# Explicit per-load slot schedule for the split weights in the output projection and feed-forward phases, with reshaped first feed-forward steps

A Trainium2 kernel in Tile, reviewed for correctness before it was run.

## The reference

~~~python
import jax, jax.numpy as jnp
from jax import lax
import numpy as np
D_MODEL = 1024
BATCH = 1
SEQ = 128
DEPTH = 1
DEC_BATCH = 1
DEC_SEQ = 512
PAST_LEN = 256
GRID_W = 64
D_MIX = D_MODEL
D_A = D_MIX // 2
D_B = D_MIX - D_A
H_A = 4
H_B = 4
DV_A = D_A // H_A
DK_A = DV_A // 2
DV_B = D_B // H_B
DK_B = DV_B // 2
R_ALPHA = 16
TAU_GLA = 16.0
CONV_K = 3
CHUNK = 64
D_FF = 4 * D_MODEL
EPS = 1e-6
SPLIT_SIZES = (H_A * DK_A, H_A * DK_A, D_A, D_A, 2 * R_ALPHA,
               H_B * DK_B, H_B * DK_B, D_B, D_B, 4 * H_B)
D_IN = sum(SPLIT_SIZES)
kernel_name = "hybrid_gla_mlstm_diffusion_step"
def rmsnorm(x, w):
    x32 = x.astype(jnp.float32)
    y = x32 * lax.rsqrt(jnp.mean(x32 * x32, axis=-1, keepdims=True) + EPS)
    return (y * w.astype(jnp.float32)).astype(x.dtype)
def head_rmsnorm(o, w):
    y = o * lax.rsqrt(jnp.mean(o * o, axis=-1, keepdims=True) + EPS)
    B, T, H, dv = o.shape
    return y.reshape(B, T, H * dv) * w.astype(jnp.float32)
def rev(a):
    return jnp.flip(a, axis=1)
def to_chunks(a):
    B, T, H = a.shape[:3]
    N = T // CHUNK
    if a.ndim == 4:
        return a.reshape(B, N, CHUNK, H, a.shape[-1]).transpose(1, 0, 3, 2, 4)
    return a.reshape(B, N, CHUNK, H).transpose(1, 0, 3, 2)
def from_chunks(o):
    N, B, H, L, d = o.shape
    return o.transpose(1, 0, 3, 2, 4).reshape(B, N * L, H, d)
def grid_dwconv(u, w, rows):
    B, T, C = u.shape
    img = u.reshape(B, rows, T // rows, C)
    out = lax.conv_general_dilated(img, w[:, :, None, :].astype(u.dtype), window_strides=(1, 1), padding='SAME',
                                   dimension_numbers=('NHWC', 'HWIO', 'NHWC'), feature_group_count=C)
    return out.reshape(B, T, C)
def gla_scan(q, k, v, g, S0):
    mask = jnp.tril(jnp.ones((CHUNK, CHUNK), dtype=bool))
    def step(S, inp):
        qc, kc, vc, gc = inp
        b = jnp.cumsum(gc, axis=2)
        diff = jnp.where(mask[:, :, None], b[:, :, :, None, :] - b[:, :, None, :, :], -jnp.inf)
        scores = jnp.einsum('bhtd,bhsd,bhtsd->bhts', qc, kc, jnp.exp(diff))
        o = jnp.einsum('bhts,bhsv->bhtv', scores, vc) + jnp.einsum('bhtd,bhdv->bhtv', qc * jnp.exp(b), S)
        bL = b[:, :, -1]
        S = jnp.exp(bL)[..., None] * S + jnp.einsum('bhsd,bhsv->bhdv', kc * jnp.exp(bL[:, :, None] - b), vc)
        return S, o
    S, o = lax.scan(step, S0.astype(jnp.float32), (to_chunks(q), to_chunks(k), to_chunks(v), to_chunks(g)))
    return from_chunks(o), S
def mlstm_scan(q, k, v, ig, lf, C0, n0, m0):
    mask = jnp.tril(jnp.ones((CHUNK, CHUNK), dtype=bool))
    def step(carry, inp):
        C, n, m = carry
        qc, kc, vc, ic, fc = inp
        F = jnp.cumsum(fc, axis=-1)
        D = jnp.where(mask, F[..., :, None] - F[..., None, :] + ic[..., None, :], -jnp.inf)
        inter = F + m[..., None]
        mt = jnp.maximum(inter, jnp.max(D, axis=-1))
        w_inter = jnp.exp(inter - mt)
        s = jnp.einsum('bhtd,bhsd->bhts', qc, kc) * jnp.exp(D - mt[..., None])
        num = jnp.einsum('bhts,bhsv->bhtv', s, vc) + w_inter[..., None] * jnp.einsum('bhtd,bhdv->bhtv', qc, C)
        den = jnp.sum(s, axis=-1) + w_inter * jnp.einsum('bhtd,bhd->bht', qc, n)
        h = num / jnp.maximum(jnp.abs(den), jnp.exp(-mt))[..., None]
        FL = F[..., -1]
        m_new = mt[..., -1]
        a = jnp.exp(FL + m - m_new)
        wk = jnp.exp(FL[..., None] - F + ic - m_new[..., None])
        C = a[..., None, None] * C + jnp.einsum('bhs,bhsd,bhsv->bhdv', wk, kc, vc)
        n = a[..., None] * n + jnp.einsum('bhs,bhsd->bhd', wk, kc)
        return (C, n, m_new), h
    f32 = jnp.float32
    (C, n, m), h = lax.scan(step, (C0.astype(f32), n0.astype(f32), m0.astype(f32)),
                            (to_chunks(q), to_chunks(k), to_chunks(v), to_chunks(ig), to_chunks(lf)))
    return from_chunks(h), C, n, m
def mixer(h, rows, S_gla, C_m, n_m, m_m, w_in, w_alpha2, b_alpha, b_mgate, conv_w, gnorm_a_w, gnorm_b_w, w_out):
    f32 = jnp.float32
    B, T, _ = h.shape
    z = h @ w_in
    qa, ka, va, ga, ra, qb, kb, vb, ob, gb = jnp.split(z, np.cumsum(SPLIT_SIZES)[:-1].tolist(), axis=-1)
    qa = qa.astype(f32).reshape(B, T, H_A, DK_A) * (DK_A ** -0.5)
    ka = ka.astype(f32).reshape(B, T, H_A, DK_A)
    va = va.astype(f32).reshape(B, T, H_A, DV_A)
    ra = ra.astype(f32).reshape(B, T, 2, R_ALPHA)
    loga = jax.nn.log_sigmoid(jnp.einsum('btzr,zrk->btzk', ra, w_alpha2.astype(f32)) + b_alpha.astype(f32)) / TAU_GLA
    loga = loga.reshape(B, T, 2, H_A, DK_A)
    oa_f, Sa_f = gla_scan(qa, ka, va, loga[:, :, 0], S_gla[:, 0])
    oa_b, Sa_b = gla_scan(rev(qa), rev(ka), rev(va), rev(loga[:, :, 1]), S_gla[:, 1])
    out_a = head_rmsnorm(oa_f + rev(oa_b), gnorm_a_w) * jax.nn.silu(ga.astype(f32))
    qk = jax.nn.silu(grid_dwconv(jnp.concatenate([qb, kb], axis=-1), conv_w, rows)).astype(f32)
    qb, kb = jnp.split(qk, 2, axis=-1)
    qb = qb.reshape(B, T, H_B, DK_B) * (DK_B ** -0.5)
    kb = kb.reshape(B, T, H_B, DK_B)
    vb = vb.astype(f32).reshape(B, T, H_B, DV_B)
    gates = gb.astype(f32).reshape(B, T, 4, H_B) + b_mgate.astype(f32)
    hb_f, C_f, n_f, m_f = mlstm_scan(qb, kb, vb, gates[:, :, 0], jax.nn.log_sigmoid(gates[:, :, 1]),
                                     C_m[:, 0], n_m[:, 0], m_m[:, 0])
    hb_b, C_b, n_b, m_b = mlstm_scan(rev(qb), rev(kb), rev(vb), rev(gates[:, :, 2]),
                                     rev(jax.nn.log_sigmoid(gates[:, :, 3])), C_m[:, 1], n_m[:, 1], m_m[:, 1])
    out_b = head_rmsnorm(hb_f + rev(hb_b), gnorm_b_w) * jax.nn.sigmoid(ob.astype(f32))
    out = jnp.concatenate([out_a, out_b], axis=-1).astype(h.dtype) @ w_out
    new_states = (jnp.stack([Sa_f, Sa_b], axis=1), jnp.stack([C_f, C_b], axis=1),
                  jnp.stack([n_f, n_b], axis=1), jnp.stack([m_f, m_b], axis=1))
    return out, new_states
def block(x, cond, rows, states, w_ada, b_ada, norm1_w, norm2_w, mix_params, w_ff1, w_ff2):
    mod = (jax.nn.silu(cond) @ w_ada + b_ada)[:, None, :]
    sh1, sc1, g1, sh2, sc2, g2 = jnp.split(mod.astype(x.dtype), 6, axis=-1)
    h = rmsnorm(x, norm1_w) * (1 + sc1) + sh1
    y, new_states = mixer(h, rows, *states, *mix_params)
    x = x + g1 * y
    h = rmsnorm(x, norm2_w) * (1 + sc2) + sh2
    x = x + g2 * (jnp.square(jax.nn.relu(h @ w_ff1)) @ w_ff2)
    return x, new_states
def setup_inputs(seed: int = 0) -> dict:
    key = jax.random.key(seed)
    ks = jax.random.split(key, 24)
    f32 = jnp.float32
    def nrm(k, shape, scale):
        return jax.random.normal(k, shape, f32) * scale
    gate_offset = jnp.array([0.0, 3.0, 0.0, 3.0], f32)[None, :, None]
    return {
        "x_prompt": nrm(ks[0], (BATCH, SEQ, D_MODEL), 1.0),
        "x_sample": nrm(ks[1], (DEC_BATCH, DEC_SEQ, D_MODEL), 1.0),
        "c": nrm(ks[2], (DEC_BATCH, D_MODEL), 1.0),
        "state_gla": nrm(ks[3], (DEC_BATCH, DEPTH, 2, H_A, DK_A, DV_A), 0.5),
        "state_mlstm_C": nrm(ks[4], (DEC_BATCH, DEPTH, 2, H_B, DK_B, DV_B), 0.5),
        "state_mlstm_n": jnp.abs(nrm(ks[5], (DEC_BATCH, DEPTH, 2, H_B, DK_B), 0.5)),
        "state_mlstm_m": nrm(ks[6], (DEC_BATCH, DEPTH, 2, H_B), 0.5),
        "c_ctx": nrm(ks[7], (D_MODEL,), 1.0),
        "w_ada": nrm(ks[8], (DEPTH, D_MODEL, 6 * D_MODEL), 0.5 * D_MODEL ** -0.5),
        "b_ada": nrm(ks[9], (DEPTH, 6 * D_MODEL), 0.02),
        "norm1_w": 1.0 + nrm(ks[10], (DEPTH, D_MODEL), 0.02),
        "norm2_w": 1.0 + nrm(ks[11], (DEPTH, D_MODEL), 0.02),
        "w_in": nrm(ks[12], (DEPTH, D_MODEL, D_IN), D_MODEL ** -0.5),
        "w_alpha2": nrm(ks[13], (DEPTH, 2, R_ALPHA, H_A * DK_A), R_ALPHA ** -0.5),
        "b_alpha": nrm(ks[14], (DEPTH, 2, H_A * DK_A), 0.1),
        "b_mgate": gate_offset + nrm(ks[15], (DEPTH, 4, H_B), 0.1),
        "conv_w": nrm(ks[16], (DEPTH, CONV_K, CONV_K, 2 * H_B * DK_B), 1.0 / CONV_K),
        "gnorm_a_w": 1.0 + nrm(ks[17], (DEPTH, D_A), 0.02),
        "gnorm_b_w": 1.0 + nrm(ks[18], (DEPTH, D_B), 0.02),
        "w_out": nrm(ks[19], (DEPTH, D_MIX, D_MODEL), D_MIX ** -0.5),
        "w_ff1": nrm(ks[20], (DEPTH, D_MODEL, D_FF), D_MODEL ** -0.5),
        "w_ff2": nrm(ks[21], (DEPTH, D_FF, D_MODEL), D_FF ** -0.5),
        "final_norm_w": 1.0 + nrm(ks[22], (D_MODEL,), 0.02),
    }
def reference(x_prompt, x_sample, c, state_gla, state_mlstm_C, state_mlstm_n, state_mlstm_m, c_ctx,
              w_ada, b_ada, norm1_w, norm2_w, w_in, w_alpha2, b_alpha, b_mgate, conv_w,
              gnorm_a_w, gnorm_b_w, w_out, w_ff1, w_ff2, final_norm_w):
    f32 = jnp.float32
    Bp = x_prompt.shape[0]
    rows_lat = x_sample.shape[1] // GRID_W
    zero_states = (jnp.zeros((Bp, 2, H_A, DK_A, DV_A), f32), jnp.zeros((Bp, 2, H_B, DK_B, DV_B), f32),
                   jnp.zeros((Bp, 2, H_B, DK_B), f32), jnp.zeros((Bp, 2, H_B), f32))
    xp = x_prompt
    xs = x_sample
    s_gla, s_C, s_n, s_m = [], [], [], []
    for l in range(DEPTH):
        mix_params = (w_in[l], w_alpha2[l], b_alpha[l], b_mgate[l], conv_w[l], gnorm_a_w[l], gnorm_b_w[l], w_out[l])
        xp, ctx_states = block(xp, c_ctx[None, :], 1, zero_states, w_ada[l], b_ada[l], norm1_w[l], norm2_w[l],
                               mix_params, w_ff1[l], w_ff2[l])
        s_gla.append(ctx_states[0]); s_C.append(ctx_states[1]); s_n.append(ctx_states[2]); s_m.append(ctx_states[3])
        cached = (state_gla[:, l], state_mlstm_C[:, l], state_mlstm_n[:, l], state_mlstm_m[:, l])
        xs, _ = block(xs, c, rows_lat, cached, w_ada[l], b_ada[l], norm1_w[l], norm2_w[l],
                      mix_params, w_ff1[l], w_ff2[l])
    y_prompt = rmsnorm(xp, final_norm_w)
    y_sample = rmsnorm(xs, final_norm_w)
    dt = x_prompt.dtype
    new_state_gla = jnp.stack(s_gla, axis=1).astype(dt)
    new_state_mlstm_C = jnp.stack(s_C, axis=1).astype(dt)
    new_state_mlstm_n = jnp.stack(s_n, axis=1).astype(dt)
    new_state_mlstm_m = jnp.stack(s_m, axis=1).astype(dt)
    return (y_prompt, y_sample, new_state_gla, new_state_mlstm_C, new_state_mlstm_n, new_state_mlstm_m)
_drawn_inputs = setup_inputs
def setup_inputs(seed=0):
    import zlib
    import numpy as np
    out = dict(_drawn_inputs(seed))
    spreads = {}
    factors = {'state_gla': 8.0,
     'state_mlstm_C': 8.0,
     'state_mlstm_n': 21.42,
     'state_mlstm_m': 8.0,
     'norm2_w': 6.131,
     'gnorm_a_w': 32.727,
     'gnorm_b_w': 40.258,
     'final_norm_w': 8.044}
    for name, (base, spread) in spreads.items():
        noise = np.random.default_rng([zlib.crc32(name.encode()), seed]).standard_normal(out[name].shape)
        drawn = base * np.exp(spread * noise) if base else spread * noise
        out[name] = __import__('jax').numpy.asarray(drawn.astype(out[name].dtype))
    for name, factor in factors.items():
        out[name] = (out[name] * factor).astype(out[name].dtype)
    return out
~~~

## The kernel before

This version passed the check below.

Parts that the change does not touch are left out, as marked.

~~~python
from contextlib import ExitStack
import numpy as np
import concourse.bacc as bacc
import concourse.bass as bass
import concourse.tile as tile
from concourse import mybir
from concourse._compat import with_exitstack
from concourse.bass_utils import run_bass_kernel_spmd
F32 = mybir.dt.float32
F32R = mybir.dt.float32r
BF16 = mybir.dt.bfloat16
U8 = mybir.dt.uint8
AF = mybir.ActivationFunctionType
ALU = mybir.AluOpType
PSUM = bass.MemoryType.PSUM
P = 128
D = 1024
NT = 5
T = NT * P
KT = D // P
EPS = 1e-6
SPANS = ((0, 384), (384, 640))
CONDS = ((0, 0, P), (1, P, T))
GW = 64
AHEAD = 2
ROWS = 8
NEG = -1.0e30
MAIN_SET = "natural_log_exp_and_others"
CB_COND, CB_N1, CB_N2, CB_BAL, CB_CONV, CB_GN, CB_BIG, CB_BFG, CB_M0, CB_BA, CB_FN, CB_SC, CB_SEL, CB_W = 0, 256, 264, 272, 276, 312, 320, 321, 322, 323, 371, 379, 381, 383
KB_ID, KB_LM, KB_W = 0, 128, 320
def const_blob():
    k = np.zeros((P, KB_W), np.float32)
    k[:, KB_ID:KB_ID + P] = np.eye(P)
    s32 = (np.arange(P) % 32)[:, None]
    t32 = np.arange(32)[None, :]
    for i, m in enumerate((1, 2, 4, 8, 16)):
        k[:, KB_LM + 32 * i:KB_LM + 32 * (i + 1)] = (s32 // (2 * m) == t32 // (2 * m)) & (s32 // m != t32 // m)
    k[:, KB_LM + 160:KB_LM + 192] = s32 == t32
    return k
@with_exitstack
def hybrid_step(ctx: ExitStack, tc: tile.TileContext, I, O):
# ... lines 42 to 47 left out
    dramp = ctx.enter_context(tc.tile_pool(name="dramp", bufs=1, space=bass.MemoryType.DRAM))
    const = ctx.enter_context(tc.tile_pool(name="const", bufs=1))
    hp = ctx.enter_context(tc.tile_pool(name="hp", bufs=1))
    stp = ctx.enter_context(tc.tile_pool(name="stp", bufs=2))
    whp = ctx.enter_context(tc.tile_pool(name="whp", bufs=3))
    wlp = ctx.enter_context(tc.tile_pool(name="wlp", bufs=3))
    sm = ctx.enter_context(tc.tile_pool(name="sm", bufs=4))
    pmx = ExitStack()
    pxx = ExitStack()
    pools = {"pm": pmx.enter_context(tc.tile_pool(name="pm", bufs=3, space=PSUM)),
             "px": pxx.enter_context(tc.tile_pool(name="pxs", bufs=3, space=PSUM, reuse_waits="tile"))}
    def bank(name):
        return pools["pm"].tile([P, 512], F32, tag="mm", name=name)
    def xbank(name):
        return pools["px"].tile([P, 512], F32, tag=pools.get("tag", "mx"), name=name)
    order = mybir.DependencyInfo(mybir.DependencyClass.NoSync, mybir.DependencyReason.DATA)
    tables = {"set": None, "users": []}
    def behind(late, early):
        tc.add_manual_dep(late, early.name, order, reason="issue order")
    def act(out, in_, func, **kw):
        ins = nc.scalar.activation(out, in_, func, **kw)
        if func in (AF.Exp, AF.Ln, AF.Silu, AF.Sigmoid):
            behind(ins.ins, tables["set"])
            tables["users"].append(ins.ins)
        return ins
    def act_set(name):
        ins = nc.scalar.preload_act_table_set(name).ins
        for u in tables["users"]:
            behind(ins, u)
        tables["set"], tables["users"] = ins, []
    def load(out, src):
        tc.keep_in_program_order(nc.sync.dma_start(out=out, in_=src))
    act_set("silu_and_others")
    cb = const.tile([P, CB_W], F32, name="cb")
    kb = const.tile([P, KB_W], F32, name="kb")
    ident = kb[:, KB_ID:KB_ID + P]
    def split_l(dst, src, hi, eng=None):
        return (eng or dve).tensor_tensor(out=dst, in0=src, in1=hi.bitcast(F32), op=ALU.subtract)
    wpools = [(whp, wlp)]
    gcol = [cb[:, CB_GN + k:CB_GN + k + 1] for k in range(KT)]
    todo = [(I["win0"][1][kk], None) for kk in range(2)]
    todo += [(I["win"][0, hf][kk], None) for hf in range(2) for kk in range(2)]
    todo += [(I["winc"][fh][kk], None) for fh in range(2) for kk in range(2)]
    todo += [(I["win"][blk, hf][kk], None) for blk in (1, 2, 3) for hf in range(2) for kk in range(2)]
    todo += [(I["wout"][n, t], gcol[2 * t:2 * t + 2]) for n in range(2) for t in range(4)]
    for f in range(32):
        todo.append((I["wff1"][f], None))
        if f % 4 == 0 and f > 0:
            todo += [(I["wff2"][f - 4 + i], None) for i in range(4)]
    todo += [(I["wff2"][28 + i], None) for i in range(4)]
    ready = []
    def fetch():
        src, scale = todo.pop(0)
        st = stp.tile([P, 1024], F32, tag="st", name="st")
        load(st, src)
        hp_, lp_ = wpools[0]
        wpools.append(wpools.pop(0))
        wh = hp_.tile([P, 1024], F32R, tag="wh", name="wh")
        wl = lp_.tile([P, 1024], F32R, tag="wl", name="wl")
        if scale is None:
            act(wh, st, AF.Copy)
            split_l(wl, st, wh)
        else:
            n = 1024 // len(scale)
            for i, g in enumerate(scale):
                s = slice(n * i, n * (i + 1))
                act(wh[:, s], st[:, s], AF.Copy, scale=g)
                stt(out=wl[:, s], in0=st[:, s], scalar=g, in1=wh[:, s].bitcast(F32),
                    op0=ALU.mult, op1=ALU.subtract)
        ready.append((wh, wl))
    def weights():
        with tc.high_priority():
            while todo and len(ready) <= AHEAD:
                fetch()
        return ready.pop(0)
    def three(out, ah, al, bh, bl, start, stop):
        mm(out, lhsT=ah, rhs=bh, start=start, stop=False)
        mm(out, lhsT=ah, rhs=bl, start=False, stop=False)
        mm(out, lhsT=al, rhs=bh, start=False, stop=stop)
    def rstd(ss, n, width, name):
        v = sm.tile([P, width], F32, tag="rs_v%d" % width, name=name + "_v")
        ts(out=v, in0=ss, scalar1=1.0 / n, scalar2=EPS, op0=ALU.mult, op1=ALU.add)
        r = sm.tile([P, width], F32, tag="rs_r%d" % width, name=name + "_r")
        act(r, v, AF.Ln)
        act(r, r, AF.Exp, scale=-0.5)
        t = sm.tile([P, width], F32, tag="rs_t%d" % width, name=name + "_t")
        tt(out=t, in0=r, in1=r, op=ALU.mult)
# ... lines 135 to 137 left out
    def sum_mm(ps, parts, lo, hi, start=True, stop=True):
        for i, a in enumerate(parts):
            mm(ps[:, 0:hi - lo], lhsT=ones, rhs=a[:, lo:hi], start=start and i == 0, stop=stop and i == len(parts) - 1)
    def rstd_all(ps, r, v, t, lo, hi):
        n = hi - lo
# ... lines 143 to 149 left out
    eps = const.tile([P, 1], F32, name="eps")
    nc.gpsimd.memset(eps, EPS)
    ones = const.tile([P, P], F32, name="ones")
    nc.gpsimd.memset(ones, 1.0)
    twos = const.tile([P, 32], F32, name="twos")
    nc.gpsimd.memset(twos, 2.0)
    wz = const.tile([P, 512], BF16, name="wz")
    nc.gpsimd.memset(wz, 0.0)
    hH = hp.tile([P, KT, T], F32R, name="hH")
    hL = hp.tile([P, KT, T], F32R, name="hL")
    AB = const.tile([P, 6, KT, 2], F32, name="AB")
    SH1, SC1, G1, SH2, SC2, G2 = range(6)
    sc = const.tile([P, KT, 32], F32, name="sc")
    su = ExitStack()
    sup = su.enter_context(tc.tile_pool(name="sup", bufs=1, reuse_waits="tile"))
    wx = sup.tile([P, KT, 48], F32, name="wx")
    xT = sup.tile([P, KT, T], F32, name="xT")
# ... lines 167 to 172 left out
    wal0 = sup.tile([96, 512], F32, name="wal0")
    wal = const.tile([96, 512], F32R, name="wal")
# ... lines 175 to 177 left out
    b1c = const.tile([P, 2, KT], F32, name="b1c")
    for i, g in enumerate((SC1, SC2)):
        ts(out=b1c[:, i, :], in0=cb[:, CB_BA + 8 * g:CB_BA + 8 * g + 8], scalar1=1.0, scalar2=None, op0=ALU.add)
    jks = []
    for k in range(KT):
        jk = sup.tile([P, T], F32, tag="jk", bufs=4, name="jk")
        act(jk, xT[:, k, :], AF.Square)
        jks.append(jk)
        if k % 2 == 1:
            tt(out=jk, in0=jks[k - 1], in1=jk, op=ALU.add)
    r1 = sup.tile([P, T], F32, name="r1")
    v1 = sup.tile([P, T], F32, name="v1")
    sqt = sup.tile([P, T], F32, name="sqt")
    def modulate(src, k):
        tmp = sup.tile([P, T], F32, tag="mt", bufs=2, name="mt")
# ... lines 193 to 226 left out
    def feat_flags(k, f, hf):
        return k == 0 and (hf == 0 or f == 0), k == KT - 1 and (hf == 0 or f == 1)
    wxs = sup.tile([P, KT, 112], F32R, name="wxs")
    nc.gpsimd.memset(wxs.bitcast(F32), 0.0)
    b0 = feat_banks("b0")
    bx = [pools["px"].tile([P, 512], F32, tag="bx%d" % i, bufs=1, name="bx%d" % i) for i in range(2)]
    w0 = []
    def ada_first(k):
        sts = []
        for r in range(2):
            st = sup.tile([P, 1024], F32, tag="sta", bufs=8, name="sta")
            load(st, I["ada0"][k, r])
            sts.append(st)
        if k == 0:
            load(wx, I["winx"])
        if k == 2:
            load(kb, I["consts"])
        if k % 2 == 0:
            q = k // 2
            st0 = sup.tile([P, 512], F32, tag="st0", bufs=2, name="st0")
            s = slice(512 * (q % 2), 512 * (q % 2) + 512)
            load(st0, I["win0"][0, q // 2, :, s])
            if q % 2 == 0:
                w0.append((whp.tile([P, 1024], F32R, tag="wh", name="wh0"),
                           wlp.tile([P, 1024], F32R, tag="wl", name="wl0")))
# ... lines 252 to 257 left out
    def ada_first_cols(k, pa):
        ada_cols(pa, ((SH1, k, 1), (SC1, k, 1)), sup.tile([P, 256], F32, tag="mr", bufs=2, name="mr"))
    def first_mm(k):
        wh0, wl0 = w0[k // 4]
        for i, (w, h) in enumerate(((wh0, hH), (wl0, hH), (wh0, hL))):
            for f in range(2):
                o = (k % 4) * 256 + f * P
                for hf, (lo, hi) in enumerate(SPANS):
                    first, last = feat_flags(k, f, hf)
                    mm(b0[f][hf], lhsT=w[:, o:o + P], rhs=h[:, k, lo:hi], start=first and i == 0, stop=last and i == 2)
    def keep_warm(n):
        for i in range(n):
            mm(bx[0], lhsT=wz[:, 0:P], rhs=wz, start=True, stop=True)
    def extra_mm(k):
        for hf, (lo, hi) in enumerate(SPANS):
            for hl in (0, 1) if k == 0 else (1, 0):
                m = 48 if hl else 112
                mm(bx[hf][0:m, 0:hi - lo], lhsT=wxs[:, k, 0:m], rhs=(hH, hL)[hl][:, k, lo:hi],
                   start=k == 0 and not hl, stop=k == KT - 1 and not hl)
    with tc.manual_schedule(engines={mybir.EngineType.PE}):
        keep_warm(16)
        sps = [xbank("ssq%d" % i) for i in range(2)]
        for k in range(1, KT, 2):
            for hf, (lo, hi) in enumerate(SPANS):
                sum_mm(sps[hf], (jks[k],), lo, hi, k == 1, k == KT - 1)
        for hf, (lo, hi) in enumerate(SPANS):
            rstd_all(sps[hf], r1, v1, sqt, lo, hi)
        pas = {}
# ... lines 286 to 289 left out
        for k in range(2):
            ada_next(k)
            if k == 0:
                act(wxs[:, :, 0:48], wx, AF.Copy)
                split_l(wxs[:, :, 64:112], wx, wxs[:, :, 0:48], nc.gpsimd)
            ada_first_cols(k, pas[k])
        for k in range(KT):
# ... lines 297 to 308 left out
    def evac_qk(pair, p, both=False):
        for f in range(2):
            for hf, (lo, hi) in enumerate(SPANS):
                o, w = zqk[:, p, 1 - f, lo:hi], 0.125 if f == 0 else 1.0
                if both and hf == 1:
                    ts(out=o, in0=pair[f][hf], scalar1=w, scalar2=None, op0=ALU.mult)
                else:
                    act(o, pair[f][hf], AF.Copy, scale=w)
# ... lines 317 to 319 left out
    su.close()
    mix = ctx.enter_context(ExitStack())
    keep_st = ctx.enter_context(ExitStack())
    keep = keep_st.enter_context(tc.tile_pool(name="keep", bufs=1, side="right", reuse_waits="tile"))
    big = mix.enter_context(tc.tile_pool(name="big", bufs=1, reuse_waits="tile"))
    t2p = mix.enter_context(tc.tile_pool(name="t2p", bufs=8, reuse_waits="tile"))
    def t2(name, n=512, dt=F32):
        return t2p.tile([P, n], dt, tag="t2", name=name)
    zqk = keep.tile([P, 2, 2, T], F32, tag="P1", name="zqk")
    igT = big.tile([P, T], F32, tag="igT", name="igT")
    lfT = big.tile([P, T], F32, tag="lfT", name="lfT")
    for t_ in (igT, lfT):
        nc.gpsimd.memset(t_, 0.0)
    gr = big.tile([48, T], F32, tag="gr", name="gr")
    ras = big.tile([96, T], F32R, tag="E", bufs=3, name="ras")
    for hf, (lo, hi) in enumerate(SPANS):
        n = hi - lo
        act(gr[:, lo:hi], bx[hf][64:112, 0:n], AF.Copy)
# ... lines 338 to 342 left out
    pxx.close()
    pxx = ctx.enter_context(ExitStack())
    pools["px"] = pxx.enter_context(tc.tile_pool(name="px", bufs=4, space=PSUM, reuse_waits="tile"))
    pools["ada"] = pxx.enter_context(tc.tile_pool(name="pada", bufs=1, space=PSUM, reuse_waits="tile"))
# ... lines 347 to 349 left out
    g1m = keep.tile([P, 2, 512], F32, name="g1m")
    def ada_steps():
        for b in (2, 3, 0, 1):
            pa = pools["ada"].tile([P, 512], F32, tag="ada", name="ada2")
            for rnd in range(2):
                with tc.high_priority():
                    sts = []
                    for kk in range(2):
                        st = stp.tile([P, 1024], F32, tag="sta", name="sta2")
                        load(st, I["ada"][b, 2 * rnd + kk])
                        sts.append(st)
                    ada_mm(pa, rnd, sts)
                if rnd == 0:
# ... lines 363 to 372 left out
    def proj_feat(name, evac, mixin=False, part=h_part):
        acc = feat_banks(name)
        for kk in range(2):
            wh, wl = weights()
            for f in range(2):
                for hf, (lo, hi) in enumerate(SPANS):
                    for k4 in range(4):
                        k = 4 * kk + k4
                        o = k4 * 256 + f * P
                        bh, bl = part(k, lo, hi)
                        three(acc[f][hf], wh[:, o:o + P], wl[:, o:o + P], bh, bl, *feat_flags(k, f, hf))
            if mixin:
                next(ada_it, None)
        with tc.high_priority():
            evac(acc)
    def proj_half(name, evac, mixin=False):
        acc = [bank(name + "%d" % i) for i in range(3)]
        for kk in range(2):
            wh, wl = weights()
            for c in range(NT):
                o = acc[c // 2][:, 256 * (c % 2):256 * (c % 2) + 256]
                for k4 in range(4):
                    k = 4 * kk + k4
                    s = slice(256 * k4, 256 * k4 + 256)
                    three(o, hH[:, k, c * P:(c + 1) * P], hL[:, k, c * P:(c + 1) * P], wh[:, s], wl[:, s],
                          k == 0 and c % 2 == 0, k == KT - 1 and (c % 2 == 1 or c == NT - 1))
            if mixin:
                next(ada_it, None)
        with tc.high_priority():
            for i in range(3):
                n = 2 if i < 2 else 1
                evac(2 * i, n, acc[i][:, 0:256 * n].rearrange("p (c v) -> p c v", v=256))
    def proj_tok(dst, mixin=False, halves=(0, 1)):
        for hf in halves:
            proj_half("pt",
                      lambda c, n, a: act(dst[:, c:c + n, 256 * hf:256 * hf + 256], a, AF.Copy), mixin)
    rm = big.tile([P, T], F32, tag="rm", name="rm")
    nc.gpsimd.memset(rm, 1.0)
    nc.gpsimd.memset(rm.rearrange("p (c t) -> p c t", t=P)[:, :, 0:1], 0.0)
    lmask = const.tile([P, 6, 32], U8, name="lmask")
    dve.tensor_copy(lmask, kb[:, KB_LM:KB_LM + 192].rearrange("p (i t) -> p i t", t=32))
    bg = keep.tile([P, 2, 2, T], F32, tag="P3", name="bg")
    SA = big.tile([P, NT, 4, P], F32, tag="P4", name="SA")
    va = keep.tile([P, NT, 512], F32, tag="P2", name="va")
    def etile(name, dt=F32):
        return big.tile([P, 2, T], dt, tag="E", bufs=3, name=name)
    def chunks(ap):
        return ap.rearrange("p (c t) -> p c t", t=P)
    ebl = const.tile([P, 4, NT], F32, name="ebl")
    half = (slice(0, 64), slice(64, P))
    for p in range(2):
# ... lines 424 to 434 left out
        tt(out=bg[:, p], in0=bg[:, p], in1=ua, op=ALU.subtract)
    proj_feat("b1", lambda acc: evac_qk(acc, 1), True)
    sds = []
    for p in range(2):
# ... lines 439 to 451 left out
        sd = t2("sd")[:, 0:320].rearrange("p (h c t) -> p h c t", h=2, t=32)
        for i, (w, x) in enumerate(((ones, x1), (twos, e1[:, 1, :]))):
            for h2 in range(2):
                ps = xbank("sd1")
# ... lines 456 to 463 left out
                else:
                    dve.copy_predicated(sd[:, h2], lmask[:, 5:6, :].to_broadcast([P, NT, 32]), v)
        sds.append(sd)
    def diag_scores(Kx, Qx, name):
        out = []
        for h2 in range(2):
            ps = xbank(name)
            r = slice(64 * h2, 64 * h2 + 64)
            for c in range(NT):
                for b in range(4):
                    s = slice(c * P + 32 * b, c * P + 32 * b + 32)
                    mm(ps[32 * b:32 * b + 32, c * 32:c * 32 + 32], lhsT=Kx[r, s], rhs=Qx[r, s],
                       start=True, stop=True)
            out.append(ps[:, 0:160].rearrange("p (c t) -> p c t", t=32))
        return out
    def merge(p, i, ps):
# ... lines 480 to 524 left out
    for p in range(2):
        for i, m in enumerate((2, 4, 8, 16)):
            e = level(p, m)
            merge(p, i + 1, diag_scores(e[:, 0, :], e[:, 1, :], "sd%d" % m))
# ... lines 529 to 538 left out
    for p in range(2):
        e = etile("ktil")
        for z in range(2):
            bz = chunks(bg[:, p, z, :])
            last = bz[:, :, P - 1:P] if z == 0 else bz[:, :, 0:1]
            tt(out=chunks(e[:, z, :]), in0=last.to_broadcast([P, NT, P]), in1=bz, op=ALU.subtract)
            for h2, r in enumerate(half):
                act(ebl[half[z], 2 * p + h2, :].unsqueeze(2), last[r], AF.Exp, scale=1.0 / 16.0)
        act(e, e, AF.Exp, scale=1.0 / 16.0)
        tt(out=e, in0=e, in1=zqk[:, p, 0:1, :].to_broadcast([P, 2, T]), op=ALU.mult)
        ktil.append(e)
        eb = etile("eb")[:, :, P:T]
        act(eb, bg[:, p, :, P:T], AF.Exp, scale=1.0 / 16.0)
        for z in range(2):
            for h2, r in enumerate(half):
                tt(out=bg[half[z], p, h2, P:T], in0=eb[r, z], in1=zqk[r, p, 1, P:T], op=ALU.mult)
    proj_tok(va, True)
    def stile(name):
        return big.tile([P, 4, 129], F32, tag="S", bufs=4, name=name)
    def step_chunks(j):
        return (0, 0) if j < 0 else (1 + j, 4 - j)
    S = [None] + [stile("S%d" % c) for c in range(1, NT)]
    for z, c in enumerate((1, NT - 1)):
        nc.scalar.dma_start(out=S[c][half[z], :, 0:P], in_=I["sgla"][half[z]])
    def gla_update(j):
# ... lines 564 to 579 left out
        if j < 0:
# ... lines 581 to 583 left out
            return
        for z, (new, old) in enumerate(((j + 2, j + 1), (3 - j, 4 - j))):
            for h in range(4):
                stt(out=S[new][half[z], h, 0:P], in0=S[old][half[z], h, 0:P], scalar=ebl[half[z], h, cs[z]:cs[z] + 1],
# ... lines 588 to 590 left out
    def head_norm(views, ss_name):
        ss = sm.tile([P, 4], F32, tag="hss", name=ss_name)
# ... lines 593 to 612 left out
    gdr = dramp.tile([2, 2, 4, T], F32, name="gdr")
    R = slice(0, 36)
    er = etile("er")
    lx = er[:, 0, :]
    FT = er[:, 1, :]
# ... lines 618 to 620 left out
    nc.gpsimd.memset(er2, 0.0)
    ts(out=igT[R], in0=igT[R], scalar1=cb[R, CB_BIG:CB_BIG + 1], scalar2=None, op0=ALU.add)
    act(lx[R], lfT[R], AF.Abs, bias=cb[R, CB_BFG:CB_BFG + 1])
    act(lx[R], lx[R], AF.Exp, scale=-1.0)
# ... lines 625 to 641 left out
    mp = const.tile([P, NT], F32, name="mp")
# ... lines 643 to 654 left out
    t4 = er2[:, 1, :]
    ts(out=t4[0:36], in0=mT[R], scalar1=-1.0, scalar2=None, op0=ALU.mult)
    for z in range(2):
        r = slice(32 * z, 32 * z + 4)
# ... lines 659 to 666 left out
    for z in range(2):
        for p in range(2):
            wr = t2("wr")
            for h2 in range(2):
                h = 2 * p + h2
                nc.gpsimd.dma_start(out=wr[64 * h2:64 * h2 + 64, :], in_=gdr[1, z, h:h + 1, P:T].to_broadcast([64, 512]))
            wreps.append(wr)
    cin = big.tile([P, 4, T], F32, tag="P5", name="cin")
    cout = big.tile([P, 4, T], F32, tag="P4", name="cout")
    for fh in range(2):
        def evac_c(acc):
            for f in range(2):
                for hf, (lo, hi) in enumerate(SPANS):
                    act(cin[:, 2 * fh + f, lo:hi], acc[f][hf], AF.Copy)
        proj_feat("cf", evac_c, True)
    for f in range(4):
# ... lines 683 to 692 left out
        for dy in (-1, 0, 1):
            for dx in (-1, 0, 1):
                if dy == 0 and dx == 0:
                    continue
                y0, y1 = max(0, -dy), ROWS - max(0, dy)
# ... lines 698 to 702 left out
    act_set(MAIN_SET)
    ts(out=cout[:, 0:2, :], in0=cout[:, 0:2, :], scalar1=0.125, scalar2=None, op0=ALU.mult)
    vb = keep.tile([P, NT, 4, 129], F32, tag="P6", name="vb")
    nc.gpsimd.memset(vb[:, :, :, P:P + 1], 1.0)
# ... lines 707 to 714 left out
    ew = const.tile([P, NT, 100], F32, name="ew")
# ... lines 716 to 719 left out
    acol = const.tile([P, NT, 36], F32, name="acol")
    act(acol, pta[:, 0:180].rearrange("p (c w) -> p c w", w=36), AF.Copy)
    qw = big.tile([P, 2, 2, 512], F32, tag="P5", name="qw")
    abl = const.tile([P, 2, 2, 4], F32, name="abl")
# ... lines 724 to 729 left out
    C = [stile("C0")]
    nc.scalar.dma_start(out=C[0], in_=I["smls"])
    def mls_update(j):
# ... lines 733 to 761 left out
        else:
            C.append(dst)
    for j in range(-1, 3):
        mls_update(j)
    for _ in ada_it:
        pass
    zga = keep.tile([P, NT, 512], F32, tag="P1", name="zga")
    pxx.close()
    pxx = ExitStack()
    psc = pxx.enter_context(tc.tile_pool(name="psc", bufs=2, space=PSUM, reuse_waits="tile"))
    pno = pxx.enter_context(tc.tile_pool(name="pno", bufs=3, space=PSUM, reuse_waits="tile"))
    zob = keep.tile([P, NT, 512], F32, tag="P3", name="zob")
    def mls_scores(c):
        tk = slice(c * P, (c + 1) * P)
        sbs = []
        for z in range(2):
# ... lines 778 to 785 left out
            for i in range(4):
                h = 2 * (i % 2) + i // 2
                act(sv[:, i, :], sv[:, i, :], AF.Exp, bias=acol[:, c, 32 * z + h:32 * z + h + 1])
            sbs.append(sb)
        pq = [psc.tile([P, 512], F32, tag="sc", name="pq") for h2 in range(2)]
        for p in range(2):
# ... lines 792 to 799 left out
    def mls_out(c, sbs):
        nb = etile("nb").rearrange("p z t -> p (z t)")[:, 0:1032].rearrange("p (z h v) -> p z h v", z=2, v=129)
        rows = [slice(0, 64), slice(64, P)]
        for z in range(2):
            pn = [pno.tile([P, 512], F32, tag="pn", name="pn") for h2 in range(2)]
            for p in range(2):
# ... lines 806 to 809 left out
                if c > 0:
                    j = c - 1 if z == 0 else 4 - c
                    for h2, r in enumerate(rows):
                        mm(o[h2], lhsT=qw[r, z, p, (c - 1) * P:c * P], rhs=C[j][r, 2 * z + p, :], start=False, stop=True)
            for h2 in range(2):
                act(nb[:, z, h2::2, :], pn[h2][:, 0:258].rearrange("p (h v) -> p h v", v=129), AF.Copy)
        den = sm.tile([P, 2, 4], F32, tag="den", name="den")
# ... lines 817 to 825 left out
    for c in range(NT):
        if c + 2 < NT:
            sq.append(mls_scores(c + 2))
        hs = mls_out(c, sq.pop(0))
        r = head_norm([hs[:, h * P:(h + 1) * P] for h in range(4)], "rb")
        for h in range(4):
            s = slice(h * P, (h + 1) * P)
            ts(out=vb[:, c, h, 0:P], in0=hs[:, s], scalar1=r[:, h:h + 1], scalar2=None, op0=ALU.mult)
    proj_tok(zga, halves=(0, 1))
    def ob_half(hf):
        s = slice(256 * hf, 256 * hf + 256)
        proj_half("ob", lambda c, n, a: act(zob[:, c:c + n, s], a, AF.Sigmoid if hf else AF.Copy))
    ob_half(0)
    pxx.close()
    pmx.close()
    pools["px"] = pools["pm"] = ctx.enter_context(tc.tile_pool(name="pf", bufs=8, space=PSUM, reuse_waits="tile"))
    pools["tag"] = "mm"
    mix.close()
    ffp = ctx.enter_context(tc.tile_pool(name="ffp", bufs=1, reuse_waits="tile"))
    xr = ffp.tile([P, NT, D], F32, name="xr")
    for c in range(NT):
        nc.scalar.dma_start(out=xr[:, c, :], in_=I["xtok"][c])
    opst = ctx.enter_context(ExitStack())
    opp = opst.enter_context(tc.tile_pool(name="opp", bufs=1, reuse_waits="tile"))
    va4 = va.rearrange("p c (h v) -> p c h v", v=P)
    zga4 = zga.rearrange("p c (h v) -> p c h v", v=P)
    zob4 = zob.rearrange("p c (h v) -> p c h v", v=P)
    outs = [tuple(opp.tile([P, 4, T], F32R, name="oa" + n) for n in "HL")]
# ... lines 854 to 863 left out
    def cond_rows(pool, tag):
        t_ = pool.tile([P, 2560], F32, tag=tag, name="cr")
        return t_[:, 0:2048].rearrange("p (n k) -> p n k", k=D), t_[:, 2048:2560].bitcast(BF16)
    def silu_rows(cr):
        nc.scalar.dma_start(out=cr, in_=I["crep"].unsqueeze(0).to_broadcast([P, 2, D]))
        for n in range(2):
            sg = stp.tile([P, 1024], F32, tag="sta", name="sg")
            act(sg, cr[:, n, :], AF.Sigmoid)
            nc.gpsimd.tensor_tensor(out=cr[:, n, :], in0=cr[:, n, :], in1=sg, op=ALU.mult)
    def ada_dot(g, ft, after=None):
        st = stp.tile([P, 1024], F32, tag="sta", name="stg")
        nc.gpsimd.dma_start(out=st, in_=I["adag"][0 if g == SH2 else 1, ft])
        for n in range(2):
            a = AB[:, g, ft, n:n + 1]
            i = stt(out=junk, in0=st, scalar=1.0, in1=cr[:, n, :], op0=ALU.mult, op1=ALU.mult, accum_out=a)
            if after is not None:
                behind(i.ins, after)
            tt(out=a, in0=a, in1=cb[:, CB_BA + 8 * g + ft:CB_BA + 8 * g + ft + 1], op=ALU.add)
# ... lines 882 to 886 left out
    outs.append(tuple(keep.tile([P, 4, T], F32R, tag=t, name="ob" + t) for t in ("P2", "P1")))
    for hf in range(2):
        s = slice(256 * hf, 256 * hf + 256)
        if hf:
            ob_half(hf)
        for c in range(NT):
            if hf == 0:
                act(zob[:, c, s], zob[:, c, s], AF.Sigmoid)
            gate_out(vb, zob4, outs[1], c, 2 * hf, 2)
    cr, junk = cond_rows(opp, "cr")
    silu_rows(cr)
    act_set(MAIN_SET)
    crd = dramp.tile([2, D], F32, name="crd")
    nc.gpsimd.dma_start(out=crd.unsqueeze(0), in_=cr[0:1])
    def wide(name):
        return ffp.tile([P, 512], F32, tag="wg", bufs=2, name=name)
    sel = wide("sel")[:, 0:2 * P].rearrange("p (n m) -> p n m", m=P)
    for n in range(2):
        act(sel[:, n, :], ones, AF.Copy, scale=cb[:, CB_SEL + n:CB_SEL + n + 1])
    g1r = opp.tile([P, 2, D], F32, name="g1r")
    for b in range(2):
        for n in range(2):
            pt = bank("g1")
            mm(pt, lhsT=sel[:, n, :], rhs=g1m[:, b, :], start=True, stop=True)
            act(g1r[:, n, 512 * b:512 * b + 512], pt, AF.Copy)
    for k in range(KT):
        ada_dot(SH2, k)
    def cond(c):
        return 0 if c == 0 else 1
    whx = opst.enter_context(tc.tile_pool(name="whx", bufs=1, reuse_waits="tile"))
    wlx = opst.enter_context(tc.tile_pool(name="wlx", bufs=1, reuse_waits="tile"))
    wpools[:] = [(whp, wlp), (whx, wlx), (whp, wlp), (whp, wlp)]
    def wout_mm(acc, w, c, t):
        for i in range(2):
            k = 2 * t + i
            oh, ol = (o[:, k % 4, c * P:(c + 1) * P] for o in outs[k // 4])
            s = slice(512 * i, 512 * i + 512)
            three(acc, oh, ol, w[0][:, s], w[1][:, s], k == 0, k == KT - 1)
    def wout_add(acc, c, s):
        with tc.high_priority():
            t_ = wide("wg")
            tt(out=t_, in0=acc, in1=g1r[:, cond(c), s], op=ALU.mult)
            tt(out=xr[:, c, s], in0=t_, in1=xr[:, c, s], op=ALU.add)
    def square_sum(c, name):
        ss = sm.tile([P, 3], F32, tag="ss3", name=name)
        for n in range(2):
            s = slice(512 * n, 512 * n + 512)
            act(ffp.tile([P, 512], BF16, tag="jk", name="jk"), xr[:, c, s], AF.Square, accum_out=ss[:, n:n + 1])
        tt(out=ss[:, 2:3], in0=ss[:, 0:1], in1=ss[:, 1:2], op=ALU.add)
        return rstd(ss[:, 2:3], D, 1, name)
    acc = [bank("wo%d" % c) for c in range(NT)]
    for t in range(4):
        w = weights()
        for c in range(NT):
            wout_mm(acc[c], w, c, t)
    for c in range(NT):
        wout_add(acc[c], c, slice(0, 512))
    xh = opp.tile([P, 5, 512], F32, tag="cr", name="xh")
    def normed(c):
        r = square_sum(c, "r2")
        for q in range(2):
            xn = xh[:, q, :]
            ts(out=xn, in0=xr[:, c, 512 * q:512 * q + 512], scalar1=r[:, 0:1], scalar2=None, op0=ALU.mult)
            pt = bank("hT")
            for i in range(4):
                nc.tensor.transpose(pt[:, i * P:(i + 1) * P], xn[:, i * P:(i + 1) * P], ident)
            u = xh[:, 2 + (2 * c + q) % 3, :]
            for i in range(4):
                k = 4 * q + i
                sl = slice(i * P, (i + 1) * P)
                a, b = AB[:, SC2, k, cond(c):cond(c) + 1], AB[:, SH2, k, cond(c):cond(c) + 1]
                if i % 2:
                    act(u[:, sl], pt[:, sl], AF.Identity, bias=b, scale=a)
                else:
                    ts(out=u[:, sl], in0=pt[:, sl], scalar1=a, scalar2=b, op0=ALU.mult, op1=ALU.add)
            uv = u.rearrange("p (k t) -> p k t", t=P)
            hv, lv = (h[:, 4 * q:4 * q + 4, c * P:(c + 1) * P] for h in (hH, hL))
            act(hv, uv, AF.Copy)
            split_l(lv, uv, hv)
    w = [weights() for t in range(4)]
    for c in range(NT):
        acc = bank("wo%d" % c)
        for t in range(4):
            wout_mm(acc, w[t], c, t)
        wout_add(acc, c, slice(512, D))
        if c > 0:
            with tc.high_priority():
                normed(c - 1)
    with tc.high_priority():
        normed(NT - 1)
    opst.close()
    keep_st.close()
    ff = ctx.enter_context(tc.tile_pool(name="ff", bufs=1, reuse_waits="tile"))
    whp2 = ctx.enter_context(tc.tile_pool(name="whp2", bufs=2, reuse_waits="tile"))
    wlp2 = ctx.enter_context(tc.tile_pool(name="wlp2", bufs=2, reuse_waits="tile"))
    wpools[:] = [(whp, wlp), (whp2, wlp2)] * 2 + [(whp, wlp)]
    FSP = ((0, 256), (256, T))
    def ff1_mm(w, lo, hi):
        wh, wl = w
        ps = bank("ff1")
        for k in range(KT):
            three(ps[:, 0:hi - lo], wh[:, k * P:(k + 1) * P], wl[:, k * P:(k + 1) * P],
                  hH[:, k, lo:hi], hL[:, k, lo:hi], k == 0, k == KT - 1)
        return ps
    def ff1(f, w, early=None):
        gh = ff.tile([P, T], F32R, tag="gh", bufs=6, name="gh")
        gl = ff.tile([P, T], F32R, tag="gl", bufs=6, name="gl")
        u = ff.tile([P, T], F32, tag="u", bufs=2, name="u")
        for lo, hi in FSP:
            ps = early if early is not None and lo == 0 else ff1_mm(w, lo, hi)
            act(u[:, lo:hi], ps[:, 0:hi - lo], AF.Relu)
        act(u, u, AF.Square)
        act(gh, u, AF.Copy)
        splits.append(split_l(gl, u, gh).ins)
        return gh, gl
    cr, junk = cond_rows(ff, "rows")
    nc.scalar.dma_start(out=cr, in_=crd.unsqueeze(0).to_broadcast([P, 2, D]))
    y = ff.tile([P, NT, D], F32, name="y")
    def ff2(g, gs, evac):
        w = [weights() for i in range(4)]
        def part(ps, c, n, ks):
            s = slice(512 * n, 512 * n + 512)
            for k in ks:
                three(ps, gs[k][0][:, c * P:(c + 1) * P], gs[k][1][:, c * P:(c + 1) * P],
                      w[k][0][:, s], w[k][1][:, s], k == 0, k == 3)
        for c in range(NT):
            pss = [bank("ff2") for n in range(2)]
            for ks in ((range(3), (3,)) if g == 7 and c == 0 else (range(4),)):
                for n in range(2):
                    part(pss[n], c, n, ks)
                    if 3 in ks:
                        evac(c, n, slice(512 * n, 512 * n + 512), pss[n])
    def acc_y(g):
        def ev(c, n, s, ps):
            if g == 0:
                act(y[:, c, s], ps, AF.Copy)
            else:
                tt(out=y[:, c, s], in0=ps, in1=y[:, c, s], op=ALU.add)
            if g == 6:
                tt(out=y[:, c, s], in0=y[:, c, s], in1=rows[:, cond(c), s], op=ALU.mult)
                tt(out=xr[:, c, s], in0=y[:, c, s], in1=xr[:, c, s], op=ALU.add)
        return ev
    def g2_rows():
        rows = ff.tile([P, 3, 1024], F32, tag="rows", name="g2r")
        nc.scalar.dma_start(out=rows[:, 2, :], in_=I["fnw"].to_broadcast([P, D]))
        for n in range(2):
            for q in range(2):
                pt = bank("g2")
                for i in range(4):
                    gb = ff.tile([P, P], F32, tag="gb", bufs=2, name="gb")
                    ts(out=gb, in0=ones, scalar1=AB[:, G2, 4 * q + i, n:n + 1], scalar2=None, op0=ALU.mult)
                    mm(pt[:, i * P:(i + 1) * P], lhsT=gb, rhs=ident, start=True, stop=True)
                act(rows[:, n, 512 * q:512 * q + 512], pt, AF.Copy)
        return rows
    splits = []
    ws = [weights() for f in range(4)]
    early = [ff1_mm(w, *FSP[0]) for w in ws]
    gs = []
    for f in range(32):
        gs.append(ff1(f, ws[f], early[f]) if f < 4 else ff1(f, weights()))
        if 5 <= f < 13:
            ada_dot(G2, f - 5, splits[f])
        if f == 17:
            rows = g2_rows()
        if f % 4 == 0 and f > 0:
            ff2(f // 4 - 1, gs[0:4], acc_y(f // 4 - 1))
            del gs[0:4]
    def last(c, n, s, ps):
        t_ = wide("yg")
        tt(out=t_, in0=ps, in1=rows[:, cond(c), s], op=ALU.mult)
        tt(out=xr[:, c, s], in0=t_, in1=xr[:, c, s], op=ALU.add)
        if n == 0:
            return
        r = square_sum(c, "r3")
        for i in range(2):
            h = slice(512 * i, 512 * i + 512)
            stt(out=xr[:, c, h], in0=xr[:, c, h], scalar=r[:, 0:1], in1=rows[:, 2, h], op0=ALU.mult, op1=ALU.mult)
            (nc.scalar if i else nc.sync).dma_start(out=O["out_y"][c, :, h], in_=xr[:, c, h])
    ff2(7, gs, last)
def lay_out(x_prompt, x_sample, c, state_gla, state_mlstm_C, state_mlstm_n, state_mlstm_m, c_ctx, w_ada, b_ada,
            norm1_w, norm2_w, w_in, w_alpha2, b_alpha, b_mgate, conv_w, gnorm_a_w, gnorm_b_w, w_out, w_ff1, w_ff2,
            final_norm_w):
    f = np.float32
    def col(v):
        return np.asarray(v, f).reshape(-1, P).T
    a = {}
    xs = np.concatenate([np.asarray(x_prompt, f).reshape(-1, D), np.asarray(x_sample, f).reshape(-1, D)])
    a["xT"] = np.ascontiguousarray(xs.T).reshape(KT, P, T)
# ... lines 1075 to 1114 left out
    a["winc"] = np.ascontiguousarray(np.stack(halves).reshape(2, 2, 4, P, 256).transpose(0, 1, 3, 2, 4)).reshape(2, 2, P, 1024)
    wx = np.concatenate([wi[:, 1536:1568], wi[:, 3104:3120]], axis=1)
    a["winx"] = np.ascontiguousarray(wx.reshape(KT, P, 48).transpose(1, 0, 2))
    blks = np.stack([wi[:, o:o + 512] for o in (512, 2080, 1024, 2592)])
    a["win"] = np.ascontiguousarray(blks.reshape(4, 2, 4, P, 2, 256).transpose(0, 4, 1, 3, 2, 5)).reshape(4, 2, 2, P, 1024)
# ... lines 1120 to 1122 left out
    a["walpha"] = np.tile(wal.reshape(32, 512), (3, 1))
# ... lines 1124 to 1134 left out
OUTS = {"out_y": (NT, P, D), "out_2": (P, 512), "out_3": (P, 4, 129), "out_5": (2, 4)}
def kernel(**inputs):
    arrays = lay_out(**inputs)
    nc = bacc.Bacc("TRN2", target_bir_lowering=False, num_devices=1)
    I = {n: nc.dram_tensor("in_%s_dram" % n, v.shape, mybir.dt.from_np(v.dtype), kind="ExternalInput").ap()
         for n, v in arrays.items()}
    O = {n: nc.dram_tensor("%s_dram" % n, s, F32, kind="ExternalOutput").ap() for n, s in OUTS.items()}
# ... lines 1142 to 1153 left out
~~~

## The change

Each weight fetch takes its high and low tiles from a queue of slot makers instead of rotating over pool pairs, so the code states which storage every load uses. During the output projection, the dead `P3` and `P6` regions of `keep` and a reused `wx` pair let the second-half weights arrive early and free the main slots for the first feed-forward weights. In the feed-forward phase the loads alternate between the three main pairs and the two extra pairs. The first two feed-forward blocks are computed in three token spans across six PSUM banks, so the PE can start before the last tokens are normalised.

~~~diff
--- before.py
+++ after.py
@@ -82,9 +82,17 @@
     kb = const.tile([P, KB_W], F32, name="kb")
     ident = kb[:, KB_ID:KB_ID + P]
     def split_l(dst, src, hi, eng=None):
         return (eng or dve).tensor_tensor(out=dst, in0=src, in1=hi.bitcast(F32), op=ALU.subtract)
-    wpools = [(whp, wlp)]
+    def slot(hp_, lp_):
+        return lambda: (hp_.tile([P, 1024], F32R, tag="wh", name="wh"), lp_.tile([P, 1024], F32R, tag="wl", name="wl"))
+    def pair_slot(pool, tag):
+        def make():
+            w = pool.tile([P, 2, 1024], F32R, tag=tag, name="w" + tag)
+            return w[:, 0, :], w[:, 1, :]
+        return make
+    main = slot(whp, wlp)
+    wpools = [main]
     gcol = [cb[:, CB_GN + k:CB_GN + k + 1] for k in range(KT)]
     todo = [(I["win0"][1][kk], None) for kk in range(2)]
     todo += [(I["win"][0, hf][kk], None) for hf in range(2) for kk in range(2)]
     todo += [(I["winc"][fh][kk], None) for fh in range(2) for kk in range(2)]
@@ -99,12 +107,11 @@
     def fetch():
         src, scale = todo.pop(0)
         st = stp.tile([P, 1024], F32, tag="st", name="st")
         load(st, src)
-        hp_, lp_ = wpools[0]
-        wpools.append(wpools.pop(0))
-        wh = hp_.tile([P, 1024], F32R, tag="wh", name="wh")
-        wl = lp_.tile([P, 1024], F32R, tag="wl", name="wl")
+        wh, wl = wpools[0]()
+        if len(wpools) > 1:
+            wpools.pop(0)
         if scale is None:
             act(wh, st, AF.Copy)
             split_l(wl, st, wh)
         else:
@@ -912,11 +919,10 @@
     for k in range(KT):
         ada_dot(SH2, k)
     def cond(c):
         return 0 if c == 0 else 1
-    whx = opst.enter_context(tc.tile_pool(name="whx", bufs=1, reuse_waits="tile"))
-    wlx = opst.enter_context(tc.tile_pool(name="wlx", bufs=1, reuse_waits="tile"))
-    wpools[:] = [(whp, wlp), (whx, wlx), (whp, wlp), (whp, wlp)]
+    extra = pair_slot(opp, "wx")
+    wpools[:] = [main] * (3 - len(ready)) + [extra, pair_slot(keep, "P3"), pair_slot(keep, "P6"), main, extra, main, main]
     def wout_mm(acc, w, c, t):
         for i in range(2):
             k = 2 * t + i
             oh, ol = (o[:, k % 4, c * P:(c + 1) * P] for o in outs[k // 4])
@@ -978,9 +984,10 @@
     keep_st.close()
     ff = ctx.enter_context(tc.tile_pool(name="ff", bufs=1, reuse_waits="tile"))
     whp2 = ctx.enter_context(tc.tile_pool(name="whp2", bufs=2, reuse_waits="tile"))
     wlp2 = ctx.enter_context(tc.tile_pool(name="wlp2", bufs=2, reuse_waits="tile"))
-    wpools[:] = [(whp, wlp), (whp2, wlp2)] * 2 + [(whp, wlp)]
+    more = slot(whp2, wlp2)
+    wpools[:] = ([main] if len(wpools) == 2 else []) + [more, main, more, main, main] * 12 + [main]
     FSP = ((0, 256), (256, T))
     def ff1_mm(w, lo, hi):
         wh, wl = w
         ps = bank("ff1")
@@ -991,10 +998,10 @@
     def ff1(f, w, early=None):
         gh = ff.tile([P, T], F32R, tag="gh", bufs=6, name="gh")
         gl = ff.tile([P, T], F32R, tag="gl", bufs=6, name="gl")
         u = ff.tile([P, T], F32, tag="u", bufs=2, name="u")
-        for lo, hi in FSP:
-            ps = early if early is not None and lo == 0 else ff1_mm(w, lo, hi)
+        for i, (lo, hi) in enumerate(FSP if early is None else ((0, 256), (256, 512), (512, T))):
+            ps = ff1_mm(w, lo, hi) if early is None else early[i]
             act(u[:, lo:hi], ps[:, 0:hi - lo], AF.Relu)
         act(u, u, AF.Square)
         act(gh, u, AF.Copy)
         splits.append(split_l(gl, u, gh).ins)
@@ -1032,19 +1039,19 @@
         for n in range(2):
             for q in range(2):
                 pt = bank("g2")
                 for i in range(4):
-                    gb = ff.tile([P, P], F32, tag="gb", bufs=2, name="gb")
+                    gb = ff.tile([P, P], F32, tag="gb", bufs=4, name="gb")
                     ts(out=gb, in0=ones, scalar1=AB[:, G2, 4 * q + i, n:n + 1], scalar2=None, op0=ALU.mult)
                     mm(pt[:, i * P:(i + 1) * P], lhsT=gb, rhs=ident, start=True, stop=True)
                 act(rows[:, n, 512 * q:512 * q + 512], pt, AF.Copy)
         return rows
     splits = []
-    ws = [weights() for f in range(4)]
-    early = [ff1_mm(w, *FSP[0]) for w in ws]
+    ws = [weights() for f in range(2)]
+    early = [[ff1_mm(w, *s) for w in ws] for s in ((0, 256), (256, 512), (512, T))]
     gs = []
     for f in range(32):
-        gs.append(ff1(f, ws[f], early[f]) if f < 4 else ff1(f, weights()))
+        gs.append(ff1(f, ws[f], [e[f] for e in early]) if f < 2 else ff1(f, weights()))
         if 5 <= f < 13:
             ada_dot(G2, f - 5, splits[f])
         if f == 17:
             rows = g2_rows()
~~~

## The check

The check is the build for the chip, then a run in the instruction-level simulator with its race detector on. The run must end, and the outputs must be finite and agree with the reference within bounds. The ways it can end:

A. it passes
B. a data race: two accesses to the same memory (SBUF, PSUM or DRAM) that nothing orders, a PSUM bank conflict among them
C. a semaphore race: a wait that different increments can meet, or an increment or clear that is not ordered with a wait and can change what the wait sees
D. deadlock or hang: instructions wait on each other for ever, whether the build finds the cycle, the simulator stops, or the run times out
E. NaN or inf turns up in an output or on the way
F. wrong values: finite, but they differ from the reference by more than the check allows
G. a read of memory that was never written or still holds another tile's data, or an access out of bounds
H. the build refuses the kernel: no space, an operand or instruction that the hardware rules do not allow, or a check of the builder such as low-precision accumulation
I. the chip stops the program with an error

## The review, before the run

**Slot queue, output projection.** `weights()` leaves two tiles in `ready` while `todo` still has items, because `AHEAD = 2`. At the first reset `[main] * (3 - len(ready))` is therefore one entry, and the queue holds eight.
- The eight `weights()` calls fetch wout2 to wout7, then ff items 0 and 1.
- Their slots are main, extra, P3, P6, main, extra, main, main.
- wout6 takes wout0's slot, ff0 takes wout1's and ff1 takes wout2's. wout7 takes wout3's `wx`. All four old tiles are last read in the first column half, which needs only five banks. Safe.

**P3 and P6.** `bg` and `zob` in P3, and `vb` in P6, are last read before the output projection. The new tile is 8192 bytes per partition against 10240 and 10320, so it fits. Tile orders the reuse by tag.

**Early feed-forward blocks.** Three spans times two weights gives six banks of eight. The widths are 256, 256 and 128, and `ff1` evacuates the same spans. Safe.

**SBUF space.** `wx` replaces `whx` plus `wlx` at equal size. `gb` with four buffers adds 1 KiB. The visible feed-forward total is roughly 205 to 208 thousand bytes, under the roughly 208 KiB (about 213 thousand bytes) that the Trainium skill's "SBUF — State Buffer" page gives as usable.

**Slot queue, feed-forward: the least trusted place.** `fetch` keeps the last entry: `if len(wpools) > 1: wpools.pop(0)`. Eight entries and eight fetches leave length 1, since the eighth does not pop. The test `[main] if len(wpools) == 2 else []` therefore adds nothing. The new queue is `[more, main, more, main, main] * 12 + [main]`, which is 61 entries.

There are 64 feed-forward items, and k0 and k1 are already fetched into main. The remaining 62 are k2 to k63.
- For k2 to k61 the entry is (k − 2) mod 5. From k0 the pattern is M M m M m, repeating. Every window of five has three main and two more, so each load reuses the slot five items back. The four weights of `ff2(0)` to `ff2(6)` fit.
- k60 is entry 58, main. k61 is entry 59, main. k62 is entry 60, the trailing `[main]`, which stays in the queue. k63 finds that same entry, main again.

k60 to k63 are `wff2[28]` to `wff2[31]`, the four weights of `ff2(7, gs, last)`. All four come from `whp` and `wlp`, which have `bufs=3`. k63 cannot be written until k60, k61 or k62 is released.

None of the three can be released. Each is read by `part` for every `c` from 0 to 4. Each `c` takes two banks, `pss = [bank("ff2") for n in range(2)]`, so five chunks need ten, and the pool has `bufs=8`. Even if PE work is reordered so that c = 0 to 3 all run their first three k, c = 4 still needs a bank. That bank is freed only after an `evac`, which follows the k = 3 matmul, which needs k63.

The cycle is: k63's write, release of a main slot, the c = 4 matmuls, a free bank, an evacuation, a matmul on k63. The split `(range(3), (3,))` for c = 0 delays k63's first use but does not break the cycle. The two `more` pairs are available once k57 and k59 are consumed, but no entry names them.

The previous rotation cycled through five entries for ever, so its last four loads never exceeded three main slots.

**Other checks.**
- Data order: `todo` and the consumption order are unchanged.
- Races: Tile inserts the semaphores, and the change adds no manual synchronisation.
- Numerics: the early span split only regroups columns; each column still sums over the same k order.
- Uninitialised reads: both halves of a pair tile are written in full, by `scale` halves or whole.

Chances: A 6%, B 1%, C 1%, D 86%, E 0.5%, F 1%, G 1%, H 3%, I 0.5%.

Forecast: D.

## The result

The version deadlocked.

~~~text
DeadlockException: Deadlock detected!
Tile wh_7918 (needed by I-7920, InstActivation from kernel.py::68) is waiting for a slot of tag 'wh' (without tag= or offset=, a tile's tag is its name) of pool 'whp' (bufs=3); all of that tag's slots are held by wh_7784, wh_7848, wh_7912.
Tile ff2_8126 (needed by I-8128, InstMatmult from kernel.py::131) is waiting for a slot of tag 'mm' of pool 'pf' (bufs=8); all of that tag's slots are held by ff2_7922, ff2_7923, ff2_7973, ff2_7974, ff2_8024, ff2_8025, ff2_8075, ff2_8076.
If the tiles on a line above must be live at the same time, raise bufs= for their tag or give some of them another tag.
  line 1149, in kernel: with tile.TileContext(nc, schedule_with_timeline_sim=True) as tc:
~~~

## The repair

A later version passed the same check. Against the failing version:

~~~diff
--- before.py
+++ after.py
@@ -980,19 +980,19 @@
                 normed(c - 1)
     with tc.high_priority():
         normed(NT - 1)
     opst.close()
     keep_st.close()
     ff = ctx.enter_context(tc.tile_pool(name="ff", bufs=1, reuse_waits="tile"))
     whp2 = ctx.enter_context(tc.tile_pool(name="whp2", bufs=2, reuse_waits="tile"))
     wlp2 = ctx.enter_context(tc.tile_pool(name="wlp2", bufs=2, reuse_waits="tile"))
     more = slot(whp2, wlp2)
-    wpools[:] = ([main] if len(wpools) == 2 else []) + [more, main, more, main, main] * 12 + [main]
+    wpools[:] = [main] * (3 - len(ready)) + [more, more] + [main, main, main, more, more] * 12 + [main]
     FSP = ((0, 256), (256, T))
     def ff1_mm(w, lo, hi):
         wh, wl = w
         ps = bank("ff1")
         for k in range(KT):
             three(ps[:, 0:hi - lo], wh[:, k * P:(k + 1) * P], wl[:, k * P:(k + 1) * P],
                   hH[:, k, lo:hi], hL[:, k, lo:hi], k == 0, k == KT - 1)
         return ps
     def ff1(f, w, early=None):
~~~

## Why

**Fault.** The new feed-forward queue puts the last four weight loads on `main`, the pools `whp` and `wlp`, which have three slots each:

`wpools[:] = ([main] if len(wpools) == 2 else []) + [more, main, more, main, main] * 12 + [main]`

**How long the queue is.** The output-projection queue has eight entries, because `3 - len(ready)` is 1. Eight fetches follow it. `fetch` drops an entry only under `if len(wpools) > 1:`, so seven entries are dropped and one remains. The test `len(wpools) == 2` is false and the prefix is empty. The new list therefore has 60 + 1 = 61 entries.

**How many loads use it.** The feed-forward phase has 64 loads, k0 to k63. Two are already fetched, so 62 remain.
- k60 is entry 58 and k61 is entry 59. Both are `main`.
- k62 is entry 60, the trailing `[main]`. Under the five-step rhythm it would have been `more`.
- That entry is never dropped, so k63 takes it again.

k60 to k63 are `wff2[28]` to `wff2[31]`, the weights of `ff2(7, gs, last)`.

**The cycle, in code order.**
- The tiles `wh_7784`, `wh_7848` and `wh_7912` are written first.
- `wh_7918` comes next. Its first write, I-7920, waits for one of those three to be released.
- The banks follow, two for each `c`. All eight slots of `pf` are held, and `ff2_8126` is the ninth bank, the first of c = 4.
- The three old tiles are read by the matmuls of every `c`, so they are not free until c = 4 has run.
- c = 4 waits for a bank. A bank is freed by `evac`, which follows the k = 3 matmul, and that matmul reads `wh_7918`.

**Tile numbers.** A plain fetch makes six numbered items: st, DMA, wh, wl, activation and subtract.
- `wh_7912` and `wh_7918` are six apart. `ff2_7922` comes straight after `wh_7918`, its wl, I-7920 and the subtract.
- The gap of 64 between `wh_7848` and `wh_7912`, like the one before it, is one fetch plus one `ff1` body.
- Only `ff2(7)` fits. `todo` runs dry there, so just two of its four `weights()` calls fetch. An earlier `ff2` would have fetched four tiles in a row, six apart.

**The repair.** The new line is `[main] * (3 - len(ready)) + [more, more] + [main, main, main, more, more] * 12 + [main]`. With two tiles ready it has 1 + 2 + 60 + 1 = 64 entries for 62 loads. The kept tail is never reached.

From k0 the pattern is now three `main`, two `more`, repeated. k60 to k62 take `main`, and k63 is entry 61, `more`. That slot was last used by an `ff1` weight, which is read before `ff2(7)`. The four weights can be live together, so the cycle is gone.

This is a cure. No buffer count was raised and no check was switched off. The trailing `[main]` plays no part in it.

Everything else in the change is the same in the passing version: `pair_slot`, the `P3` and `P6` reuse, `extra`, the three early spans and `gb` with four buffers. None of these caused the deadlock.

**Not settled.** No run separates the two effects of the repair, the longer list and the shifted rhythm. By the count, `[more, main]` as the tail of the old list would also put k62 on `more` (not run).

## On a chip

The build stopped at the cycle, so no program reached a chip. Had the same waits been emitted, the engines would have hung: the Trainium skill's "Debugging Trainium Hangs" page lists an unsatisfiable set of dependencies or semaphore waits as a cause of hangs. No run on a chip is shown.

## The review in hindsight

The review was right in both letter and mechanism. The deciding step was to count the queue against its consumers: "which is 61 entries" against "The remaining 62 are k2 to k63". It then read the kept last entry as a second `main` for k63.

It also followed the reordered case through, noting that "five chunks need ten, and the pool has `bufs=8`". That matches the second line of the tool's message, where eight banks are held and a ninth is wanted.

It also worked out that `len(wpools)` is 1 at the second reset, so the conditional prefix adds nothing. No real flaw shows in its argument about the fault.

## What to carry to other kernels

When a rotating choice of buffers is replaced by a finite list, count the list against every load that draws from it, and check what happens at the tail, above all when the last entry repeats. For each group of tiles that must be live together, count how many fall on each pool and compare that with `bufs`, the last group included. Do not rely on the scheduler to run later work first, because it also needs PSUM banks, and those may be freed only by the step that waits.
